# A change to a kernel

A Trainium2 kernel in Tile for eight cores. Each change is traced through the code before it is run; then its result is given, and at the end why.

## The inputs

From the reference program:

~~~python
D_MODEL = 1024
BATCH = 1
SEQ = 512
DEPTH = 4
CHUNK = 64
N_META = 16
N_MIXERS = 3
N_POOL_LAYERS = (DEPTH + 2) // 3
N_DIFF_LAYERS = (DEPTH + 1) // 3
N_CONV_LAYERS = DEPTH // 3
POOL_WINDOWS = (2, 4, 8, 16)
POOL_GROUP = D_MODEL // len(POOL_WINDOWS)
DA_HEADS = 8
DA_HEAD_DIM = D_MODEL // (2 * DA_HEADS)
Q_BLOCK = 128
REL_BUCKETS = 32
REL_MAX_DIST = 128
CONV_WIDTH = 31
FFN_HIDDEN = ((8 * D_MODEL + 3 * 256 - 1) // (3 * 256)) * 256
RMS_EPS = 1e-6
LN_EPS = 1e-5
SUBLN_EPS = 1e-5
kernel_name = 'hybrid_pool_diffattn_conformer_trunk'
_drawn_inputs = setup_float32
def setup_float32(seed: int = 0) -> dict:
    key = jax.random.key(0)
    ks = jax.random.split(key, 32)
    D, F = D_MODEL, FFN_HIDDEN
    return {
        'x': _normal(ks[0], (BATCH, SEQ, D), 1.0),
        'meta_tokens': _normal(ks[1], (N_META, D), 1.0),
        'norm_mix_g': 1.0 + _normal(ks[2], (DEPTH, D), 0.05),
        'norm_ffn_g': 1.0 + _normal(ks[3], (DEPTH, D), 0.05),
        'final_norm_g': 1.0 + _normal(ks[4], (D,), 0.05),
        'rel_bias_table': _normal(ks[5], (REL_BUCKETS, DA_HEADS), 0.5),
        'pool_w': _normal(ks[6], (N_POOL_LAYERS, len(POOL_WINDOWS), POOL_GROUP, POOL_GROUP), POOL_GROUP ** -0.5),
        'pool_b': _normal(ks[7], (N_POOL_LAYERS, D), 0.02),
        'pool_scale': 0.5 + _normal(ks[8], (N_POOL_LAYERS, D), 0.05),
        'attn_w_qkv': _normal(ks[9], (N_DIFF_LAYERS, D, 3 * D), D ** -0.5),
        'attn_w_o': _normal(ks[10], (N_DIFF_LAYERS, D, D), D ** -0.5),
        'attn_lambda_q1': _normal(ks[11], (N_DIFF_LAYERS, DA_HEAD_DIM), 0.1),
        'attn_lambda_k1': _normal(ks[12], (N_DIFF_LAYERS, DA_HEAD_DIM), 0.1),
        'attn_lambda_q2': _normal(ks[13], (N_DIFF_LAYERS, DA_HEAD_DIM), 0.1),
        'attn_lambda_k2': _normal(ks[14], (N_DIFF_LAYERS, DA_HEAD_DIM), 0.1),
        'attn_subln_g': 1.0 + _normal(ks[15], (N_DIFF_LAYERS, 2 * DA_HEAD_DIM), 0.05),
        'conv_w_in': _normal(ks[16], (N_CONV_LAYERS, D, 2 * D), D ** -0.5),
        'conv_b_in': _normal(ks[17], (N_CONV_LAYERS, 2 * D), 0.02),
        'conv_dw_w': _normal(ks[18], (N_CONV_LAYERS, CONV_WIDTH, D), CONV_WIDTH ** -0.5),
        'conv_dw_b': _normal(ks[19], (N_CONV_LAYERS, D), 0.02),
        'conv_ln_g': 1.0 + _normal(ks[20], (N_CONV_LAYERS, D), 0.05),
        'conv_ln_b': _normal(ks[21], (N_CONV_LAYERS, D), 0.02),
        'conv_w_out': _normal(ks[22], (N_CONV_LAYERS, D, D), D ** -0.5),
        'conv_b_out': _normal(ks[23], (N_CONV_LAYERS, D), 0.02),
        'ffn_w_gate': _normal(ks[24], (DEPTH, D, F), D ** -0.5),
        'ffn_w_up': _normal(ks[25], (DEPTH, D, F), D ** -0.5),
        'ffn_w_down': _normal(ks[26], (DEPTH, F, D), F ** -0.5),
    }
def setup_float32(seed=0):
    import zlib
    import numpy as np
    out = dict(_drawn_inputs(seed))
    spreads = {}
    factors = {'conv_b_in': 6.062, 'conv_dw_b': 3.624, 'conv_ln_b': 6.416, 'conv_b_out': 4.35}
    for name, (base, spread) in spreads.items():
        noise = np.random.default_rng([zlib.crc32(name.encode()), seed]).standard_normal(out[name].shape)
        drawn = base * np.exp(spread * noise) if base else spread * noise
        out[name] = __import__('jax').numpy.asarray(drawn.astype(out[name].dtype))
    for name, factor in factors.items():
        out[name] = (out[name] * factor).astype(out[name].dtype)
    return out
def setup_inputs():
    return {k: jnp.asarray(v).astype(jnp.bfloat16) for k, v in setup_float32(0).items()}
~~~

## The kernel

This version passes the check below.

~~~python
import math
import numpy as np
import ml_dtypes
import concourse.bass as bass
from concourse import mybir
AF = mybir.ActivationFunctionType
OP = mybir.AluOpType
AX = mybir.AxisListType
BF = mybir.dt.bfloat16
F32 = mybir.dt.float32
I32 = mybir.dt.int32
GROUPS = [list(range(8))]
EIGHT = ("core_a", "core_b", "hbm")
D = 1024
HID = 352
HP = 384
WINS = (2, 4, 8, 16)
LAM_INIT = 0.8 - 0.6 * math.exp(-0.3)
HALO = 15
LEAD = 3.0
STREAMS = (("A", 18, 0), ("B", 16, 144), ("C", 16, 272), ("D", 16, 400))
KT = [(0, 16), (16, 128), (144, 128), (272, 128), (400, 128)]
A0, A1, A2 = 1.8766170975431378, -1.2521378448162193, 0.3755209388266804
B1, B0 = A1 / A2, A0 / A2
MAGIC = float(0x5F3759DF)
def input_shard_spec():
    return {
        "ffn_w_gate": (None, None, EIGHT),
        "ffn_w_up": (None, None, EIGHT),
        "ffn_w_down": (None, EIGHT, None),
        "rel_bias_table": (None, EIGHT),
        "conv_dw_w": (None, None, EIGHT),
        "conv_dw_b": (None, EIGHT),
        "attn_w_o": (None, EIGHT, None),
    }
def _bucket(rel):
    n = abs(rel)
    off = 16 if rel > 0 else 0
    if n < 8:
        return off + n
    edges = (8, 12, 16, 23, 32, 46, 64, 91)
    return off + 7 + sum(n >= e for e in edges)
def _pool_matrices():
    g1 = np.zeros((8, 80, 5 * 34), np.float32)
    g2 = np.zeros((62, 2, 5, 16), np.float32)
    p3 = np.zeros((8, 33, 4, 18), np.float32)
    for s in range(8):
        a = np.zeros((80, 5, 18), np.float32)
        b = np.zeros((80, 5, 16), np.float32)
        start = max(18 * s - 31, 0)
        for t in range(18):
            g = 18 * s + t
            def row(tok):
                return tok if tok < 16 else 16 + tok - 16 - start
            for w, win in enumerate(WINS):
                cnt = min(g + 1, win)
                for tok in range(g - cnt + 1, g + 1):
                    a[row(tok), w, t] += 1.0 / cnt
                    p3[s, tok - 18 * s + HALO, w, t] += 1.0 / cnt
                a[row(g), w, t] -= 1.0
                p3[s, t + HALO, w, t] -= 1.0
            a[row(g), 4, t] = 1.0
        for t in range(16):
            for w, win in enumerate(WINS):
                for k in range(win):
                    b[49 + t + HALO - k, w, t] += 1.0 / win
                b[49 + t + HALO, w, t] -= 1.0
            b[49 + t + HALO, 4, t] = 1.0
        g1[s, :, :90] = a.reshape(80, 90)
        g1[s, :, 90:] = b.reshape(80, 80)
    for i in range(2):
        for t in range(16):
            r = 31 * i + t + HALO
            for w, win in enumerate(WINS):
                for k in range(win):
                    g2[r - k, i, w, t] += 1.0 / win
                g2[r, i, w, t] -= 1.0
            g2[r, i, 4, t] = 1.0
    return g1.reshape(640, 170), g2.reshape(62, 160), p3.reshape(264, 72)
C_ID, C_J, C_ONE, C_MROW, C_NEG, C_EPS = 0, 128, 256, 384, 512, 576
C_S18, C_S16, C_G2, C_ONE2, C_W = 832, 976, 1104, 1264, 1392
def _consts():
    b16 = ml_dtypes.bfloat16
    g1, g2, p3 = _pool_matrices()
    c = np.zeros((128, C_W), np.float32)
    c[:, C_ID:C_ID + 128] = np.eye(128)
    c[:, C_J:C_J + 128] = np.eye(128)[::-1]
    c[:, C_ONE:C_ONE + 128] = 1.0 / D
    c[0, C_MROW:C_MROW + 64] = 1.0
    c[0, C_NEG:C_NEG + 64] = -1e30
    for i, eps in enumerate((1e-6, 1e-5)):
        hi = np.float32(np.float32(eps).astype(b16))
        c[0, C_EPS + 128 * i:C_EPS + 128 * i + 128] = hi
        c[1, C_EPS + 128 * i:C_EPS + 128 * i + 128] = np.float32(eps) - hi
    for d in range(8):
        c[d, C_S18 + d * 18:C_S18 + (d + 1) * 18] = 1.0
        c[d, C_S16 + d * 16:C_S16 + (d + 1) * 16] = 1.0
    c[0:62, C_G2:C_G2 + 160] = g2
    c[0:2, C_ONE2:C_ONE2 + 128] = 1.0
    oh = np.zeros((32, 656), np.float32)
    for i in range(655):
        oh[_bucket(i - 527), i] = 1.0
    return c.astype(b16), oh.astype(b16), g1.astype(b16), p3.astype(b16)
class Stream:
    pass
def kernel(tc, ins, outs):
    from contextlib import ExitStack
    with ExitStack() as es:
        _body(es, tc, tc.nc, ins, outs[0])
def _body(es, tc, nc, ins, out):
    V, S, P, T = nc.vector, nc.scalar, nc.gpsimd, nc.tensor
    const = es.enter_context(tc.sbuf_pool(name="const", bufs=1))
    wpool = es.enter_context(tc.sbuf_pool(name="weights", bufs=1))
    work = es.enter_context(tc.sbuf_pool(name="work", bufs=1))
    psum = es.enter_context(tc.psum_pool(name="psum", bufs=1))
    def mmtile(name, dtype=F32):
        return psum.tile([128, 512 if dtype == F32 else 1024], dtype, name=name, tag="mm", bufs=8)
    pid = nc.sync.partition_id()
    c_np, oh_np, g1_np, p3_np = _consts()
    c_d = nc.inline_tensor(c_np, name="cc_c")
    oh_d = nc.inline_tensor(oh_np, name="oh_c")
    g1_d = nc.inline_tensor(g1_np, name="g1_c")
    p3_d = nc.inline_tensor(p3_np, name="p3_c")
    wgu = [wpool.tile([128, 8, 2, HP], BF, name=f"wgu{l}", tag=f"wgu{l % 3}") for l in range(3)]
    wd = [wpool.tile([128, 3, D], BF, name=f"wd{l}", tag=f"wd{l % 3}") for l in range(3)]
    wqkv = wpool.tile([128, 8, 384], BF, name="wqkv")
    wo = wpool.tile([128, D], BF, name="wo")
    wcin = wpool.tile([128, 8, 256], BF, name="wcin")
    pw = [wpool.tile([128, 8, 256], BF, name=f"pw{l}") for l in range(2)]
    cst = const.tile([128, C_W], BF, name="cst")
    warm = const.tile([128, 1], F32, name="warm")
    V.memset(warm[:], 0.0)
    x2 = ins["x"][0]
    early = wpool.tile([128, 8, D], BF, name="early", tag="wcout")
    X1, X2 = early[0:80, 0, :], early[0:62, 1, :]
    nc.scalar.dma_start(out=X1[0:16, :], in_=ins["meta_tokens"][:, :])
    S.activation(warm[:], warm[:], AF.Exp)
    xs_a = nc.s_assert_within(pid * 18 - ((pid + 7) >> 3) * 18 - ((pid + 6) >> 3) * 13, 0, 95)
    G1 = const.tile([80, 170], BF, name="G1")
    vecE = const.tile([128, 128], BF, name="vecE")
    vecL = const.tile([128, 128], BF, name="vecL")
    V.memset(vecE[:], 0.0)
    V.memset(vecL[:], 0.0)
    bo8 = const.tile([8, 3, 128], BF, name="bo8")
    rows8 = "l (r p) -> (l r) p"
    nc.sync.dma_start(out=X1[16:49, :], in_=x2[bass.ds(xs_a, 33), :])
    nc.sync.dma_start(out=X1[49:80, :], in_=x2[bass.ds(pid * 16 + 113, 31), :])
    nc.scalar.dma_start(out=cst[:], in_=c_d[:, :])
    nc.sync.dma_start(out=G1[:], in_=g1_d[bass.ds(pid * 80, 80), :])
    for r0, x0 in ((0, 241), (31, 369)):
        nc.sync.dma_start(out=X2[r0:r0 + 31, :], in_=x2[bass.ds(pid * 16 + x0, 31), :])
    nc.sync.dma_start(out=vecE[0:32, :], in_=ins["norm_mix_g"][:, :].rearrange(rows8, p=128))
    nc.sync.dma_start(out=vecE[32:64, :], in_=ins["norm_ffn_g"][:, :].rearrange(rows8, p=128))
    nc.sync.dma_start(out=vecE[64:72, :], in_=ins["final_norm_g"][:].rearrange("(r p) -> r p", p=128))
    nc.sync.dma_start(out=vecE[72:88, :], in_=ins["pool_scale"][:, :].rearrange(rows8, p=128))
    nc.sync.dma_start(out=pw[0][:], in_=ins["pool_w"][0].rearrange("g (k p) d -> p (g k) d", p=128))
    nc.sync.dma_start(out=bo8[:, 0:2, :], in_=ins["pool_b"][:, :].rearrange("l (r p) -> r l p", p=128))
    def ffn_loads(l):
        g = lambda: ins["ffn_w_gate"][l].rearrange("(c p) n -> p c n", p=128)
        u = lambda: ins["ffn_w_up"][l].rearrange("(c p) n -> p c n", p=128)
        d = ins["ffn_w_down"][l]
        yield wgu[l][:, :, 0, 0:HID], g()
        yield wgu[l][:, :, 1, 0:HID], u()
        yield wd[l][:, 0:2, :], d[0:256, :].rearrange("(c p) n -> p c n", p=128)
        yield wd[l][0:96, 2, :], d[256:352, :]
    for l in range(3):
        P.memset(wgu[l][:, :, :, HID:HP], 0.0)
        P.memset(wd[l][96:128, 2, :], 0.0)
    for o, i in ffn_loads(0):
        nc.sync.dma_start(out=o, in_=i)
    for i in range(3):
        nc.sync.dma_start(
            out=wqkv[:, :, 128 * i:128 * i + 128],
            in_=ins["attn_w_qkv"][0][:, bass.ds(pid * 128 + 1024 * i, 128)].rearrange("(c p) n -> p c n", p=128))
    oh = const.tile([32, 656], BF, name="oh")
    nc.sync.dma_start(out=oh[:], in_=oh_d[:, :])
    tab = const.tile([32, 1], BF, name="tab")
    nc.sync.dma_start(out=tab[:], in_=ins["rel_bias_table"][:, :])
    lamv = const.tile([128, 4, 64], BF, name="lamv")
    P3A = const.tile([33, 72], BF, name="P3A")
    def later_loads():
        yield [(lamv[:, i, :], ins["attn_lambda_" + nm][:, :].partition_broadcast(128))
               for i, nm in enumerate(("q1", "k1", "q2", "k2"))]
        yield [(wo[:], ins["attn_w_o"][0]), (vecL[48:49, :], ins["attn_subln_g"][:, :]),
               (vecL[0:8, :], ins["conv_ln_g"][:, :].rearrange(rows8, p=128)),
               (vecL[8:16, :], ins["conv_ln_b"][:, :].rearrange(rows8, p=128)),
               (vecL[16:47, :], ins["conv_dw_w"][0]),
               (vecL[47:48, :], ins["conv_dw_b"][:, :])]
        yield [(bo8[:, 2, :], ins["conv_b_out"][0].rearrange("(r p) -> r p", p=128)),
               (vecL[49:50, :], ins["conv_b_in"][:, bass.ds(pid * 128, 128)]),
               (vecL[50:51, :], ins["conv_b_in"][:, bass.ds(pid * 128 + 1024, 128)])]
        late["vec"] = True
        for x in ffn_loads(1):
            yield [x]
        for i in range(2):
            yield [(wcin[:, :, 128 * i:128 * i + 128],
                    ins["conv_w_in"][0][:, bass.ds(pid * 128 + 1024 * i, 128)].rearrange("(c p) n -> p c n", p=128))]
        wcout = wpool.tile([128, 8, D], BF, name="wcout", tag="wcout")
        late["wcout"] = wcout
        for c in range(0, 8, 2):
            yield [(wcout[:, c:c + 2, :], ins["conv_w_out"][0][128 * c:128 * c + 256, :].rearrange("(c p) n -> p c n", p=128))]
        for x in ffn_loads(2):
            yield [x]
        wgu.append(wpool.tile([128, 8, 2, HP], BF, name="wgu3", tag="wgu0"))
        wd.append(wpool.tile([128, 3, D], BF, name="wd3", tag="wd0"))
        V.memset(wgu[3][:, :, :, HID:HP], 0.0)
        V.memset(wd[3][96:128, 2, :], 0.0)
        yield [(pw[1][:], ins["pool_w"][1].rearrange("g (k p) d -> p (g k) d", p=128)), (P3A[:], p3_d[bass.ds(pid * 33, 33), :])]
        for x in ffn_loads(3):
            yield [x]
    late = {}
    loads = later_loads()
    def pump(ap):
        for k, (o, i) in enumerate(next(loads, [])):
            if k == 0:
                first = o
                while len(first.shape) > 2:
                    first = first[:, 0]
                V.tensor_copy(out=first[0:1, 0:1], in_=ap)
            nc.sync.dma_start(out=o, in_=i)
    ident = cst[:, C_ID:C_ID + 128]
    J = cst[:, C_J:C_J + 128]
    ones = cst[:, C_ONE:C_ONE + 128]
    def rsq(v, shape, tag):
        p, n = shape
        t = [work.tile([128, n], F32, name=f"r{i}_" + tag, tag=f"r{i}_" + tag, bufs=1)[:p, :] for i in range(3)]
        y0, a, b = t
        V.tensor_scalar(out=y0.bitcast(I32), in0=v.bitcast(I32), scalar1=-0.5, scalar2=MAGIC, op0=OP.mult, op1=OP.add)
        V.tensor_tensor(out=a, in0=v, in1=y0, op=OP.mult)
        V.tensor_tensor(out=b, in0=a, in1=y0, op=OP.mult)
        V.scalar_tensor_tensor(out=a, in0=b, scalar=B1, in1=b, op0=OP.add, op1=OP.mult)
        V.scalar_tensor_tensor(out=b, in0=a, scalar=B0, in1=y0, op0=OP.add, op1=OP.mult)
        return b
    gT = const.tile([128, 88], F32, name="gT")
    gL = const.tile([128, 51], F32, name="gL")
    extra = const.tile([128, 8], F32, name="extra")
    lam_neg = const.tile([128, 1], F32, name="lam_neg")
    diag = const.tile([128, 31, 128], BF, name="diag")
    H = const.tile([128, 528], BF, name="H")
    def setup_early():
        tp = mmtile("tpv", BF)
        T.transpose(tp[:, 0:128], vecE[:], ident)
        V.tensor_scalar(out=gT[:, 0:72], in0=tp[:, 0:72], scalar1=A2, scalar2=None, op0=OP.mult)
        V.tensor_copy(out=gT[:, 72:88], in_=tp[:, 72:88])
    def setup_bias():
        gv = const.tile([1, 656], BF, name="gv")
        for a, b in ((0, 512), (512, 656)):
            ps = mmtile("gvps")
            T.matmul(ps[0:1, 0:b - a], tab[:], oh[:, a:b], start=True, stop=True)
            V.tensor_copy(out=gv[:, a:b], in_=ps[0:1, 0:b - a])
        gd = nc.dram_tensor("bias_line", [656], BF)
        nc.sync.dma_start(out=gd[:].unsqueeze(0), in_=gv[:])
        nc.sync.dma_start(out=H[:], in_=bass.AP(gd, 0, [[1, 128], [1, 528]]))
    def setup_late():
        tp = mmtile("tpv", BF)
        T.transpose(tp[:, 0:128], vecL[:], ident)
        V.tensor_copy(out=gL[:], in_=tp[:, 0:51])
        V.tensor_scalar(out=gL[:, 0:8], in0=gL[:, 0:8], scalar1=A2, scalar2=None, op0=OP.mult)
        V.tensor_scalar(out=gL[:, 16:47], in0=gL[:, 16:47], scalar1=0.5, scalar2=None, op0=OP.mult)
        V.tensor_scalar(out=extra[:, 0:1], in0=gL[:, 48:49], scalar1=(1.0 - LAM_INIT) * A2, scalar2=None, op0=OP.mult)
        V.tensor_scalar(out=extra[:, 1:2], in0=gL[:, 50:51], scalar1=0.5, scalar2=None, op0=OP.mult)
        pr = const.tile([128, 2, 64], F32, name="lam_pr")
        sm = const.tile([128, 2], F32, name="lam_sm")
        lv = lamv[:].rearrange("p (a b) d -> p a b d", b=2)
        V.tensor_tensor(out=pr[:], in0=lv[:, :, 0, :], in1=lv[:, :, 1, :], op=OP.mult)
        V.tensor_reduce(out=sm[:], in_=pr[:], axis=AX.X, op=OP.add)
        S.activation(sm[:], sm[:], AF.Exp)
        V.tensor_tensor(out=lam_neg[:], in0=sm[:, 1:2], in1=sm[:, 0:1], op=OP.subtract)
        V.tensor_scalar(out=lam_neg[:], in0=lam_neg[:], scalar1=-LAM_INIT, scalar2=None, op0=OP.add)
    diag_done = [-1]
    def setup_diag(k):
        for j in range(diag_done[0], min(31, diag_done[0] + k)):
            V.tensor_scalar(out=diag[:, j, :], in0=ident, scalar1=gL[:, 16 + j:17 + j], scalar2=None, op0=OP.mult)
            diag_done[0] = j + 1
    streams = []
    for i, (nm, n, t0) in enumerate(STREAMS):
        st = Stream()
        st.i, st.nm, st.n, st.N, st.t0 = i, nm, n, 8 * n, t0
        st.h = const.tile([128, 8 * n], F32, name="h" + nm)
        st.prev = streams[-1] if streams else None
        st.marks = set()
        st.sel = cst[0:8, C_S18:C_S18 + 144] if n == 18 else cst[0:8, C_S16:C_S16 + 128]
        streams.append(st)
    kT = const.tile([128, 528], BF, name="kT")
    Vt = const.tile([128, 5, 128], BF, name="Vt")
    uT = const.tile([128, 30 + 528], BF, name="uT")
    flip = [0]
    def evac(dst, src, scale=None):
        flip[0] ^= 1
        if flip[0]:
            if scale is None:
                S.copy(dst, src)
            else:
                S.mul(dst, src, scale)
        elif scale is None:
            V.tensor_copy(out=dst, in_=src)
        else:
            V.tensor_scalar(out=dst, in0=src, scalar1=scale, scalar2=None, op0=OP.mult)
    def exchange(st, dst, src, gather):
        with tc.collective(replica_groups=GROUPS, shared_outs=[dst], sems=1, stream=st.nm) as cc:
            (recv,) = cc.sems
            if gather:
                inc = cc.remote_dma_broadcast_einops(dst, src, remote_sem=recv,
                                                      repeat="R p f -> S p R f" if gather is True else gather)
            else:
                inc = cc.remote_dma_broadcast_einops(dst, src, remote_sem=recv, rearrange="R p S f -> S p R f")
            cc.wait_inc(recv, inc, acquire=[dst])
    def bcast(cols, n):
        return cols.unsqueeze(2).to_broadcast([128, 8, n])
    def norm(st, gcol, out_ap=None):
        n, N, nm = st.n, st.N, st.nm
        sq = work.tile([128, N], BF, name="sq" + nm, tag="sq" + nm)
        S.activation(sq[:], st.h[:], AF.Square)
        hg = work.tile([128, 8, n], F32, name="hg" + nm, tag="hg" + nm)
        V.tensor_tensor(out=hg[:], in0=st.h[:].rearrange("p (d t) -> p d t", t=n), in1=bcast(gT[:, gcol:gcol + 8], n),
                        op=OP.mult)
        yield 0.0, 0.6
        ss = mmtile("ss")
        T.matmul(ss[:, :n], cst[0:2, C_EPS:C_EPS + 128], cst[0:2, C_ONE2:C_ONE2 + n], start=True, stop=False)
        for d in range(8):
            T.matmul(ss[:, :n], ones, sq[:, d * n:(d + 1) * n], start=False, stop=(d == 7))
        rs = rsq(ss[:, :n], (128, n), nm)
        if out_ap is None:
            xt = work.tile([128, 8, n], BF, name="xs" + nm, tag="xs" + nm)
            out_ap = xt[:]
        V.tensor_tensor(out=out_ap, in0=hg[:], in1=rs.unsqueeze(1).to_broadcast([128, 8, n]), op=OP.mult)
        st.xs = out_ap
        if "ffn0" in st.marks:
            pump(out_ap[0:1, 0, 0:1])
    def norm_gather(st, gcol):
        yield from norm(st, gcol)
        xa = work.tile([128, 8, st.N], BF, name="xa" + st.nm, tag="xa" + st.nm)
        exchange(st, xa[:], st.xs.rearrange("p d t -> p (d t)"), True)
        st.xa = xa[:].rearrange("p r (d t) -> p r d t", t=st.n)
        yield 0.3, 3.6
    def add_h(st, acc):
        V.tensor_tensor(out=st.h[:], in0=st.h[:], in1=acc[:, :st.N], op=OP.add)
    def reduce_into_h(st):
        acc = mmtile("acc")
        for r in range(8):
            T.matmul(acc[:, :st.N], ident, st.rv[:, r, :], start=(r == 0), stop=(r == 7))
        add_h(st, acc)
    def scatter_partials(st, lhs_list, rhs_list, scale):
        n, N, nm = st.n, st.N, st.nm
        snd = work.tile([128, 8, N], BF, name="snd" + nm, tag="snd" + nm)
        sv = snd[:].rearrange("p s (d t) -> p d s t", t=n)
        per = 512 // N
        K = len(rhs_list)
        for d0 in range(0, 8, per):
            nd = min(per, 8 - d0)
            p_ = mmtile("dn")
            for d in range(nd):
                for m in range(K):
                    T.matmul(p_[:, d * N:(d + 1) * N], lhs_list(m, d0 + d), rhs_list[m], start=(m == 0), stop=(m == K - 1))
            evac(sv[:, d0:d0 + nd, :, :], p_[:, :nd * N].rearrange("p (d s t) -> p d s t", d=nd, t=n), scale)
        rcv = work.tile([128, 8, N], BF, name="rcv" + nm, tag="rcv" + nm)
        exchange(st, rcv[:], snd[:], False)
        st.rv = rcv
    def ffn(st, l):
        n, N, nm, xa = st.n, st.N, st.nm, st.xa
        g_, u_ = mmtile("g"), mmtile("u")
        for half, p_ in enumerate((g_, u_)):
            for m in range(3):
                for d in range(8):
                    T.matmul(p_[:, m * N:(m + 1) * N], wgu[l][:, d, half, m * 128:(m + 1) * 128], xa[:, :, d, :],
                             start=(d == 0), stop=(d == 7))
        hid = work.tile([128, 3 * N], BF, name="hid" + nm, tag="hid" + nm)
        th = work.tile([128, 3 * N], F32, name="th" + nm, tag="th" + nm)
        if l < 2:
            S.activation(th[:], g_[:, :3 * N], AF.Tanh, scale=0.5)
            V.scalar_tensor_tensor(out=th[:], in0=th[:], scalar=1.0, in1=g_[:, :3 * N], op0=OP.add, op1=OP.mult)
        else:
            S.activation(th[:], g_[:, :3 * N], AF.Silu)
        V.tensor_tensor(out=hid[:], in0=th[:], in1=u_[:, :3 * N], op=OP.mult)
        pump(hid[0:1, 0:1])
        yield 3.3, 1.6
        scatter_partials(st, lambda m, d: wd[l][:, m, d * 128:(d + 1) * 128],
                         [hid[:, m * N:(m + 1) * N] for m in range(3)], 0.5 if l < 2 else None)
        yield 1.7, 2.8
        reduce_into_h(st)
        yield 0.6, 0.4
    def pool0_norm(g, X, K, PM, W):
        junk = early[0:80, 3 + g, :]
        ssq = work.tile([80, 1], F32, name=f"ssq0{g}")
        S.activation(junk[:K], X, AF.Square, scale=1.0 / 32.0, accum_out=ssq[:K])
        V.tensor_scalar(out=ssq[:K], in0=ssq[:K], scalar1=1e-6, scalar2=None, op0=OP.add)
        rs = rsq(ssq[:K], (K, 1), f"p{g}")
        pm = work.tile([80, 170], BF, name=f"pm{g}")
        V.tensor_scalar(out=pm[:K, :W], in0=PM, scalar1=rs, scalar2=None, op0=OP.mult)
        return pm[:K, :W]
    def pool0(st):
        n, N, nm = st.n, st.N, st.nm
        g, c0 = st.i // 2, (0, 90, 0, 80)[st.i]
        X, PM = (X1, G1) if g == 0 else (X2, cst[0:62, C_G2:C_G2 + 160])
        PS = pms[g]
        pp, acc = mmtile("pp"), mmtile("acc")
        for d in range(8):
            T.matmul(acc[:, d * n:(d + 1) * n], X[:, d * 128:(d + 1) * 128], PM[:, c0 + 4 * n:c0 + 5 * n], start=True, stop=True)
        V.tensor_copy(out=st.h[:], in_=acc[:, :N])
        for d in range(8):
            w = c0 + (d // 2) * n
            T.matmul(pp[:, d * n:(d + 1) * n], X[:, d * 128:(d + 1) * 128], PS[:, w:w + n], start=True, stop=True)
        pl = work.tile([128, 8, n], BF, name="pl" + nm)
        V.tensor_tensor(out=pl[:], in0=pp[:, :N].rearrange("p (d t) -> p d t", t=n), in1=bcast(gT[:, 0:8], n), op=OP.mult)
        yield 0.5, 0.5
        mix = mmtile("mix")
        T.matmul(mix[:, :N], bo8[:, 0, :], st.sel, start=True, stop=False)
        for d in range(8):
            g = d // 2
            for k in range(2):
                T.matmul(mix[:, d * n:(d + 1) * n], pw[0][:, 2 * g + k, (d % 2) * 128:(d % 2) * 128 + 128],
                         pl[:, 2 * g + k, :], start=False, stop=(d == 7 and k == 1))
        add_scaled(st, mix, 72)
        yield 0.5, 0.8
    def add_scaled(st, mix, col):
        t = work.tile([128, 8, st.n], F32, name="ms" + st.nm, tag="hg" + st.nm)
        V.tensor_tensor(out=t[:], in0=mix[:, :st.N].rearrange("p (d t) -> p d t", t=st.n), in1=bcast(gT[:, col:col + 8], st.n),
                        op=OP.mult)
        V.tensor_tensor(out=st.h[:], in0=st.h[:], in1=t[:].rearrange("p d t -> p (d t)"), op=OP.add)
    def qkv(st):
        n, N, t0, nm, xa = st.n, st.N, st.t0, st.nm, st.xa
        st.qT = work.tile([128, N], BF, name="qT" + nm)
        p_ = mmtile("qkv")
        for i in range(3):
            for d in range(8):
                T.matmul(p_[:, i * N:(i + 1) * N], wqkv[:, d, 128 * i:128 * i + 128], xa[:, :, d, :],
                         start=(d == 0), stop=(d == 7))
        vT = work.tile([128, N], BF, name="vT" + nm)
        S.copy(vT[:], p_[:, 2 * N:3 * N])
        V.tensor_copy(out=kT[:, t0:t0 + N], in_=p_[:, N:2 * N])
        S.mul(st.qT[:], p_[:, :N], 0.125)
        st.vT = vT
        st.marks.add("qkv")
        yield 1.7, 0.6
    def attend(st):
        n, N, t0, nm = st.n, st.N, st.t0, st.nm
        tiles = KT[:2] if st.i == 0 else [KT[st.i + 1]]
        nt = len(tiles)
        ssq = work.tile([128, nt], F32, name="ssq" + nm)
        state = []
        for ti, (q0, qn) in enumerate(tiles):
            nk = q0 + qn
            segs = [(0, nk)] if nk <= 512 else [(0, 272), (272, nk)]
            sc = []
            for c in range(2):
                pss = []
                for si, (s0, s1) in enumerate(segs):
                    L = s1 - s0
                    ps = mmtile("sc")[:, 0:L]
                    T.matmul(ps[:qn], st.qT[64 * c:64 * c + 64, q0 - t0:q0 - t0 + qn],
                             kT[64 * c:64 * c + 64, s0:s1], start=True, stop=False)
                    m0 = max(s0, nk - 64)
                    masked = qn == 128 and s1 > m0
                    T.matmul(ps[:qn], J[:, :qn], H[:, 400 - q0 + s0:400 - q0 + s1], start=False, stop=not masked)
                    if masked:
                        T.matmul(ps[:qn, m0 - s0:L], cst[0:1, C_MROW:C_MROW + qn], cst[0:1, C_NEG:C_NEG + s1 - m0],
                                 start=False, stop=True)
                    pss.append(ps)
                sc.append(pss)
            Pc, rc = [], []
            for c in range(2):
                nm_ = work.tile([128, 3], F32, name="negm", tag="negm", bufs=8)
                for si in range(len(segs)):
                    V.tensor_reduce(out=nm_[:qn, si:si + 1], in_=sc[c][si][:qn], axis=AX.X, op=OP.max, negate=True)
                nmax = nm_[:qn, 0:1]
                if len(segs) == 2:
                    V.tensor_tensor(out=nm_[:qn, 2:3], in0=nm_[:qn, 0:1], in1=nm_[:qn, 1:2], op=OP.min)
                    nmax = nm_[:qn, 2:3]
                pr = work.tile([128, 528], BF, name="prob", tag="prob", bufs=8)
                sm = work.tile([128, 4], F32, name="sums", tag="sums", bufs=8)
                for si, (s0, s1) in enumerate(segs):
                    S.activation(pr[:qn, s0:s1], sc[c][si][:qn], AF.Exp, bias=nmax, accum_out=sm[:qn, si:si + 1])
                Pc.append(pr)
                rc.append(sm)
            for c in range(2):
                sm = rc[c]
                tot = sm[:qn, 0:1]
                if len(segs) == 2:
                    V.tensor_tensor(out=sm[:qn, 2:3], in0=sm[:qn, 0:1], in1=sm[:qn, 1:2], op=OP.add)
                    tot = sm[:qn, 2:3]
                rr = sm[:qn, 3:4]
                V.reciprocal(out=rr, in_=tot)
                dg = work.tile([128, 128], BF, name="dg", tag="dg", bufs=8)
                if c == 0:
                    V.tensor_scalar(out=dg[:qn, :qn], in0=ident[:qn, :qn], scalar1=rr, scalar2=None, op0=OP.mult)
                else:
                    V.tensor_scalar(out=dg[:qn, :qn], in0=ident[:qn, :qn], scalar1=rr, scalar2=lam_neg[:qn],
                                    op0=OP.mult, op1=OP.mult)
                rc[c] = dg
            state.append((q0, qn, nk, Pc, rc))
        for ki, (k0, kn) in enumerate(KT):
            if t0 <= k0 < t0 + N:
                tp = mmtile("tpk", BF)
                T.transpose(tp[:kn, 0:128], st.vT[:, k0 - t0:k0 - t0 + kn], ident)
                V.tensor_copy(out=Vt[:kn, ki, :], in_=tp[:kn, 0:128])
        yield 0.6 + 0.25 * st.i, 2.2
        wTs = []
        for ti, (q0, qn, nk, Pc, rc) in enumerate(state):
            kts = [(ki, k0, kn) for ki, (k0, kn) in enumerate(KT) if k0 < nk]
            wT = work.tile([128, 5, 128], BF, name="wT", tag="wT", bufs=4)
            big = mmtile("wtb") if len(kts) > 1 else None
            tgt = mmtile("wt0")
            for ki, k0, kn in kts:
                dst = tgt[:kn, 0:qn] if ki == 0 else big[:kn, (ki - 1) * 128:(ki - 1) * 128 + qn]
                for c in range(2):
                    T.matmul(dst, Pc[c][:qn, k0:k0 + kn], rc[c][:qn, :qn], start=(c == 0), stop=(c == 1))
                if ki == 0:
                    V.tensor_copy(out=wT[:kn, 0, :qn], in_=dst)
            if big is not None:
                nb = len(kts) - 1
                evac(wT[:, 1:1 + nb, :].rearrange("p a b -> p (a b)"), big[:, :nb * 128])
            wTs.append((wT, kts))
        yield 0.3 + 0.15 * st.i, 0.7
        opss = []
        for ti, (q0, qn, nk, Pc, rc) in enumerate(state):
            wT, kts = wTs[ti]
            ops = mmtile("ops")
            for i, (ki, k0, kn) in enumerate(kts):
                T.matmul(ops[:qn, :128], wT[:kn, ki, :qn], Vt[:kn, ki, :], start=(i == 0), stop=(i == len(kts) - 1))
            jk = work.tile([128, 128], BF, name="jk", tag="jk", bufs=2)
            S.activation(jk[:qn], ops[:qn, :128], AF.Square, scale=128.0 ** -0.5, accum_out=ssq[:qn, ti:ti + 1])
            ob = work.tile([128, 128], F32, name="ob", tag="ob", bufs=5)
            V.tensor_copy(out=ob[:qn], in_=ops[:qn, :128])
            opss.append(ob)
        ons = []
        for ti, (q0, qn, nk, Pc, rc) in enumerate(state):
            v1 = ssq[:qn, ti:ti + 1]
            V.tensor_scalar(out=v1, in0=v1, scalar1=1e-5, scalar2=None, op0=OP.add)
            rs = rsq(v1, (qn, 1), f"o{nm}{ti}")
            on = work.tile([128, 128], BF, name="on", tag="on", bufs=5)
            V.tensor_scalar(out=on[:qn], in0=opss[ti][:qn], scalar1=rs, scalar2=None, op0=OP.mult)
            ons.append(on)
        yield 0.3, 2.4
        oT = work.tile([128, N], BF, name="oT" + nm)
        tp = mmtile("tpo", BF)
        for ti, (q0, qn, nk, Pc, rc) in enumerate(state):
            T.transpose(tp[:, q0 - t0:q0 - t0 + qn], ons[ti][:qn, :], ident[:qn, :qn])
        S.mul(oT[:], tp[:, :N], extra[:, 0:1])
        yield 0.1, 0.4
        scatter_partials(st, lambda m, d: wo[:, d * 128:(d + 1) * 128], [oT[:]], None)
        yield 0.6, 3.3
        reduce_into_h(st)
        yield 0.6, 0.4
    def conv(st):
        n, N, t0, nm, xa = st.n, st.N, st.t0, st.nm, st.xa
        if t0 == 0:
            V.memset(uT[:, 0:30], 0.0)
        p_ = mmtile("cag")
        for i in (1, 0):
            for d in range(8):
                T.matmul(p_[:, i * N:(i + 1) * N], wcin[:, d, 128 * i:128 * i + 128], xa[:, :, d, :],
                         start=(d == 0), stop=(d == 7))
        th = work.tile([128, N], F32, name="cth" + nm, tag="f0" + nm)
        ab = work.tile([128, N], F32, name="cab" + nm, tag="f1" + nm)
        S.activation(th[:], p_[:, N:2 * N], AF.Tanh, bias=extra[:, 1:2], scale=0.5)
        S.activation(ab[:], p_[:, 0:N], AF.Identity, bias=gL[:, 49:50])
        V.scalar_tensor_tensor(out=uT[:, 30 + t0:30 + t0 + N], in0=th[:], scalar=1.0, in1=ab[:], op0=OP.add, op1=OP.mult)
        st.marks.add("conv")
        yield 1.1, 1.2
        dw = mmtile("dw")
        for j in range(31):
            T.matmul(dw[:, :N], diag[:, j, :], uT[:, t0 + j:t0 + j + N], start=(j == 0), stop=(j == 30))
        snd = work.tile([128, 8, n], BF, name="csnd" + nm)
        S.activation(snd[:].rearrange("p s t -> p (s t)"), dw[:, :N], AF.Identity, bias=gL[:, 47:48])
        rcv = work.tile([128, 8, n], BF, name="crcv" + nm)
        exchange(st, rcv[:], snd[:], False)
        yield 2.1, 2.3
        mu = mmtile("mu")
        for r in range(8):
            T.matmul(mu[:, :n], ones, rcv[:, r, :], start=(r == 0), stop=(r == 7))
        xc = work.tile([128, 8, n], F32, name="xc" + nm, tag="f0" + nm)
        V.tensor_tensor(out=xc[:], in0=rcv[:], in1=mu[:, :n].unsqueeze(1).to_broadcast([128, 8, n]), op=OP.subtract)
        sq = work.tile([128, 8, n], BF, name="csq" + nm, tag="sq" + nm)
        S.activation(sq[:], xc[:], AF.Square)
        V.tensor_tensor(out=xc[:], in0=xc[:], in1=bcast(gL[:, 0:8], n), op=OP.mult)
        yield 0.3, 0.9
        vr = mmtile("vr")
        T.matmul(vr[:, :n], cst[0:2, C_EPS + 128:C_EPS + 256], cst[0:2, C_ONE2:C_ONE2 + n], start=True, stop=False)
        for r in range(8):
            T.matmul(vr[:, :n], ones, sq[:, r, :], start=False, stop=(r == 7))
        rs = rsq(vr[:, :n], (128, n), nm)
        V.tensor_tensor(out=xc[:], in0=xc[:], in1=rs.unsqueeze(1).to_broadcast([128, 8, n]), op=OP.mult)
        V.tensor_tensor(out=xc[:], in0=xc[:], in1=bcast(gL[:, 8:16], n), op=OP.add)
        z = work.tile([128, 8, n], BF, name="lz" + nm)
        S.activation(z[:], xc[:], AF.Silu)
        yield 0.3, 2.6
        acc = mmtile("acc")
        T.matmul(acc[:, :N], bo8[:, 2, :], st.sel, start=True, stop=False)
        for d in range(8):
            for r in range(8):
                T.matmul(acc[:, d * n:(d + 1) * n], late["wcout"][:, r, d * 128:(d + 1) * 128], z[:, r, :],
                         start=False, stop=(d == 7 and r == 7))
        add_h(st, acc)
        yield 1.7, 0.4
    def pool3(st):
        n, N, nm = st.n, st.N, st.nm
        yh = work.tile([128, 8, HALO + n], BF, name="yh" + nm)
        yield from norm(st, 24, yh[:, :, HALO:])
        hs = work.tile([128, 8, HALO], BF, name="hs" + nm)
        V.tensor_copy(out=hs[:], in_=yh[:, :, n:n + HALO])
        hr = work.tile([128, 9, 8 * HALO], BF, name="hr" + nm)
        st.hr = hr
        exchange(st, hr[:, 1:9, :], hs[:].rearrange("p d t -> p (d t)"), True)
        if st.prev is None:
            V.memset(hr[:, 0, :], 0.0)
        st.marks.add("halo")
        yield 0.3, 4.6
        if st.prev is not None:
            V.tensor_copy(out=hr[:, 0, :], in_=st.prev.hr[:, 8, :])
        K = HALO + n
        PM = P3A if st.i == 0 else cst[0:31, C_G2:C_G2 + 80]
        dpid = nc.vector.partition_id()
        V.tensor_copy(out=yh[:, :, 0:HALO].unsqueeze(1),
                      in_=hr[:, bass.ds(dpid, 1), :].rearrange("p o (d t) -> p o d t", t=HALO))
        yield 0.0, 0.6
        z = work.tile([128, D], BF, name="z3" + nm, tag="snd" + nm)
        for b in range(2):
            zp = mmtile("zp")
            for g in range(2):
                for k in range(2):
                    c = 2 * (2 * b + g) + k
                    T.matmul(zp[:K, 256 * g:256 * g + 256], yh[:, c, :], pw[1][:, c, :], start=(k == 0), stop=(k == 1))
            evac(z[:K, 512 * b:512 * b + 512], zp[:K, :512])
        yield 1.1, 0.7
        mix = mmtile("mix")
        T.matmul(mix[:, :N], bo8[:, 1, :], st.sel, start=True, stop=False)
        for d in range(8):
            w = d // 2
            T.matmul(mix[:, d * n:(d + 1) * n], z[:K, d * 128:(d + 1) * 128], PM[:K, w * n:(w + 1) * n],
                     start=False, stop=(d == 7))
        add_scaled(st, mix, 80)
        yield 0.3, 0.8
    def finish(st):
        n, N, nm = st.n, st.N, st.nm
        yield from norm(st, 64)
        yield 0.3, 2.0
        tp = mmtile("tpf", BF)
        for d in range(8):
            T.transpose(tp[:n, d * 128:(d + 1) * 128], st.xs[:, d, :], ident)
        fs = work.tile([n, D], BF, name="fs" + nm, tag="snd" + nm)
        S.copy(fs[:, 0:512], tp[:n, 0:512])
        V.tensor_copy(out=fs[:, 512:1024], in_=tp[:n, 512:1024])
        o2 = out[0]
        if st.i == 0:
            fr = wpool.tile([n, 8, D], BF, name="fr" + nm, tag="wcout")
            exchange(st, fr[:], fs[:], True)
            nc.sync.dma_start(out=o2[0:2, :], in_=fr[16:18, 0, :])
            nc.sync.dma_start(out=o2[2:128, :].rearrange("(r t) d -> t r d", t=n), in_=fr[:, 1:8, :])
        else:
            fr = work.tile([N, D], BF, name="fr" + nm, tag="rcv" + nm)
            exchange(st, fr[:], fs[:], "R p f -> S (R p) f")
            nc.sync.dma_start(out=o2[st.t0 - 16:st.t0 - 16 + N, :], in_=fr[:])
        yield 0.6, 1.0
    def program(st):
        yield from pool0(st)
        yield from norm_gather(st, 32)
        for l in range(4):
            yield from ffn(st, l)
            st.marks.add(f"ffn{l}")
            if l == 0:
                yield from norm_gather(st, 8)
                yield from qkv(st)
                yield "qkv"
                yield from attend(st)
            elif l == 1:
                yield from norm_gather(st, 16)
                yield "conv"
                yield from conv(st)
            elif l == 2:
                yield "halo"
                yield from pool3(st)
            if l < 3:
                yield from norm_gather(st, 32 + 8 * (l + 1))
        yield from finish(st)
    setup_early()
    pms = [pool0_norm(0, X1, 80, G1[:], 170), pool0_norm(1, X2, 62, cst[0:62, C_G2:C_G2 + 160], 160)]
    progs = {st.i: program(st) for st in streams}
    ready = {st.i: 0.1 * st.i for st in streams}
    done = {st.i: 0.0 for st in streams}
    gate = {}
    now = 0.0
    nstep = 0
    while progs:
        ok = [i for i in progs if i not in gate or i == 0 or gate[i] in streams[i - 1].marks]
        base = min(done[k] for k in progs)
        i = min(ok, key=lambda k: (max(ready[k], now), done[k] - base > LEAD, k))
        try:
            r = next(progs[i])
        except StopIteration:
            del progs[i]
            continue
        if isinstance(r, str):
            gate[i] = r
            continue
        gate.pop(i, None)
        now = max(now, ready[i]) + r[0]
        done[i] += r[0]
        ready[i] = now + r[1]
        nstep += 1
        if nstep == 12:
            setup_bias()
        if "vec" in late and diag_done[0] == -1:
            diag_done[0] = 0
            setup_late()
        elif 0 <= diag_done[0] < 31:
            setup_diag(2)
~~~

## The check

Each version is built for the chip and then run in the instruction-level simulator with its race detector on. The run must end, and the outputs must be finite and agree with the reference within bounds. A version can fail by a data race, a semaphore race, a deadlock, NaN or inf, wrong values, a read of memory that it has not written, or a refusal by the build. The simulator fills memory that was never written with NaN and refuses most reads of bytes that still belong to an earlier tile. Tile gives a tile its slot at its first write; tiles of one tag take their slots in the order in which the code first writes them, while other ready work may be reordered; a deadlock over slots is found when the kernel is built. The race detector takes semaphore waits and drains, with what follows from them, as order. Queue order serves between TensorE's matmuls and transposes, except in the row-tile case below; on another engine it does not order a compute instruction's write after an earlier compute instruction's read, whatever the distance. It also counts as data races, when nothing orders them, two engines on one PSUM bank and 32-partition quadrant, reads included; two matmuls from different row tiles of one tiling mode into one bank and quadrant; and two Pool instructions in which different Q7 cores both read or both write the same 16 partitions, the cores being counted from each operand's start partition. A wait on an engine's compute instruction covers its earlier compute instructions. Most reads of SBUF or PSUM bytes last written under another tensor's name are refused, padding included.

## Change 1, to the kernel above

~~~diff
--- before.py
+++ after.py
@@ -159,26 +159,27 @@
         g = lambda: ins["ffn_w_gate"][l].rearrange("(c p) n -> p c n", p=128)
         u = lambda: ins["ffn_w_up"][l].rearrange("(c p) n -> p c n", p=128)
         d = ins["ffn_w_down"][l]
-        yield wgu[l][:, :, 0, 0:HID], g()
-        yield wgu[l][:, :, 1, 0:HID], u()
-        yield wd[l][:, 0:2, :], d[0:256, :].rearrange("(c p) n -> p c n", p=128)
+        for c in range(0, 8, 4):
+            yield wgu[l][:, c:c + 4, 0, 0:HID], g()[:, c:c + 4, :]
+            yield wgu[l][:, c:c + 4, 1, 0:HID], u()[:, c:c + 4, :]
+        yield wd[l][:, 0, :], d[0:128, :]
+        yield wd[l][:, 1, :], d[128:256, :]
         yield wd[l][0:96, 2, :], d[256:352, :]
     for l in range(3):
         P.memset(wgu[l][:, :, :, HID:HP], 0.0)
         P.memset(wd[l][96:128, 2, :], 0.0)
     for o, i in ffn_loads(0):
         nc.sync.dma_start(out=o, in_=i)
-    for i in range(3):
-        nc.sync.dma_start(
-            out=wqkv[:, :, 128 * i:128 * i + 128],
-            in_=ins["attn_w_qkv"][0][:, bass.ds(pid * 128 + 1024 * i, 128)].rearrange("(c p) n -> p c n", p=128))
     oh = const.tile([32, 656], BF, name="oh")
-    nc.sync.dma_start(out=oh[:], in_=oh_d[:, :])
     tab = const.tile([32, 1], BF, name="tab")
-    nc.sync.dma_start(out=tab[:], in_=ins["rel_bias_table"][:, :])
     lamv = const.tile([128, 4, 64], BF, name="lamv")
     P3A = const.tile([33, 72], BF, name="P3A")
     def later_loads():
+        for i in range(3):
+            yield [(wqkv[:, :, 128 * i:128 * i + 128],
+                    ins["attn_w_qkv"][0][:, bass.ds(pid * 128 + 1024 * i, 128)].rearrange("(c p) n -> p c n", p=128))]
+        yield [(oh[:], oh_d[:, :]), (tab[:], ins["rel_bias_table"][:, :])]
+        late["qkv"] = late["bias"] = True
         yield [(lamv[:, i, :], ins["attn_lambda_" + nm][:, :].partition_broadcast(128))
                for i, nm in enumerate(("q1", "k1", "q2", "k2"))]
         yield [(wo[:], ins["attn_w_o"][0]), (vecL[48:49, :], ins["attn_subln_g"][:, :]),
@@ -192,32 +193,44 @@
         late["vec"] = True
         for x in ffn_loads(1):
             yield [x]
+        late["ffn1"] = True
         for i in range(2):
             yield [(wcin[:, :, 128 * i:128 * i + 128],
                     ins["conv_w_in"][0][:, bass.ds(pid * 128 + 1024 * i, 128)].rearrange("(c p) n -> p c n", p=128))]
         wcout = wpool.tile([128, 8, D], BF, name="wcout", tag="wcout")
+        late["wcin"] = True
+        for c in range(8):
+            yield [(wcout[:, c, :], ins["conv_w_out"][0][128 * c:128 * c + 128, :])]
         late["wcout"] = wcout
-        for c in range(0, 8, 2):
-            yield [(wcout[:, c:c + 2, :], ins["conv_w_out"][0][128 * c:128 * c + 256, :].rearrange("(c p) n -> p c n", p=128))]
         for x in ffn_loads(2):
             yield [x]
+        late["ffn2"] = True
         wgu.append(wpool.tile([128, 8, 2, HP], BF, name="wgu3", tag="wgu0"))
         wd.append(wpool.tile([128, 3, D], BF, name="wd3", tag="wd0"))
         V.memset(wgu[3][:, :, :, HID:HP], 0.0)
         V.memset(wd[3][96:128, 2, :], 0.0)
         yield [(pw[1][:], ins["pool_w"][1].rearrange("g (k p) d -> p (g k) d", p=128)), (P3A[:], p3_d[bass.ds(pid * 33, 33), :])]
+        late["pool"] = True
         for x in ffn_loads(3):
             yield [x]
+        late["ffn3"] = True
     late = {}
+    npump = [0]
     loads = later_loads()
-    def pump(ap):
-        for k, (o, i) in enumerate(next(loads, [])):
-            if k == 0:
-                first = o
-                while len(first.shape) > 2:
-                    first = first[:, 0]
-                V.tensor_copy(out=first[0:1, 0:1], in_=ap)
-            nc.sync.dma_start(out=o, in_=i)
+    def pump(ap, groups=2):
+        npump[0] += 1
+        for _ in range(groups):
+            for o, i in next(loads, []):
+                if ap is not None:
+                    first = o
+                    while len(first.shape) > 2:
+                        first = first[:, 0]
+                    V.tensor_copy(out=first[0:1, 0:1], in_=ap)
+                    ap = None
+                nc.sync.dma_start(out=o, in_=i)
+    def ensure(label):
+        while label not in late:
+            pump(None, 1)
     ident = cst[:, C_ID:C_ID + 128]
     J = cst[:, C_J:C_J + 128]
     ones = cst[:, C_ONE:C_ONE + 128]
@@ -325,7 +338,7 @@
             out_ap = xt[:]
         V.tensor_tensor(out=out_ap, in0=hg[:], in1=rs.unsqueeze(1).to_broadcast([128, 8, n]), op=OP.mult)
         st.xs = out_ap
-        if "ffn0" in st.marks:
+        if npump[0] or st.i == 3:
             pump(out_ap[0:1, 0, 0:1])
     def norm_gather(st, gcol):
         yield from norm(st, gcol)
@@ -357,6 +370,8 @@
         exchange(st, rcv[:], snd[:], False)
         st.rv = rcv
     def ffn(st, l):
+        if l:
+            ensure(f"ffn{l}")
         n, N, nm, xa = st.n, st.N, st.nm, st.xa
         g_, u_ = mmtile("g"), mmtile("u")
         for half, p_ in enumerate((g_, u_)):
@@ -419,6 +434,7 @@
         V.tensor_tensor(out=st.h[:], in0=st.h[:], in1=t[:].rearrange("p d t -> p (d t)"), op=OP.add)
     def qkv(st):
         n, N, t0, nm, xa = st.n, st.N, st.t0, st.nm, st.xa
+        ensure("qkv")
         st.qT = work.tile([128, N], BF, name="qT" + nm)
         p_ = mmtile("qkv")
         for i in range(3):
@@ -543,6 +559,7 @@
         yield 0.6, 0.4
     def conv(st):
         n, N, t0, nm, xa = st.n, st.N, st.t0, st.nm, st.xa
+        ensure("wcin")
         if t0 == 0:
             V.memset(uT[:, 0:30], 0.0)
         p_ = mmtile("cag")
@@ -557,6 +574,7 @@
         V.scalar_tensor_tensor(out=uT[:, 30 + t0:30 + t0 + N], in0=th[:], scalar=1.0, in1=ab[:], op0=OP.add, op1=OP.mult)
         st.marks.add("conv")
         yield 1.1, 1.2
+        setup_diag(31)
         dw = mmtile("dw")
         for j in range(31):
             T.matmul(dw[:, :N], diag[:, j, :], uT[:, t0 + j:t0 + j + N], start=(j == 0), stop=(j == 30))
@@ -584,6 +602,7 @@
         z = work.tile([128, 8, n], BF, name="lz" + nm)
         S.activation(z[:], xc[:], AF.Silu)
         yield 0.3, 2.6
+        ensure("wcout")
         acc = mmtile("acc")
         T.matmul(acc[:, :N], bo8[:, 2, :], st.sel, start=True, stop=False)
         for d in range(8):
@@ -613,6 +632,7 @@
         V.tensor_copy(out=yh[:, :, 0:HALO].unsqueeze(1),
                       in_=hr[:, bass.ds(dpid, 1), :].rearrange("p o (d t) -> p o d t", t=HALO))
         yield 0.0, 0.6
+        ensure("pool")
         z = work.tile([128, D], BF, name="z3" + nm, tag="snd" + nm)
         for b in range(2):
             zp = mmtile("zp")
@@ -662,6 +682,7 @@
                 yield from qkv(st)
                 yield "qkv"
                 yield from attend(st)
+                st.marks.add("attn")
             elif l == 1:
                 yield from norm_gather(st, 16)
                 yield "conv"
@@ -697,10 +718,10 @@
         done[i] += r[0]
         ready[i] = now + r[1]
         nstep += 1
-        if nstep == 12:
+        if late.pop("bias", False):
             setup_bias()
         if "vec" in late and diag_done[0] == -1:
             diag_done[0] = 0
             setup_late()
-        elif 0 <= diag_done[0] < 31:
+        elif 0 <= diag_done[0] < 31 and "attn" in streams[1].marks:
             setup_diag(2)
~~~

### Trace

1. Hunks in order.
 - `ffn_loads` yields four gate/up pieces of [128,4,352] and three `wd` pieces: 7 groups instead of 4.
 - The `wqkv`, `oh` and `tab` loads move from the preamble into `later_loads`.
 - Labels are put into `late` ("qkv", "bias", "ffn1", "wcin", "wcout", "ffn2", "pool", "ffn3"), and `wcout` loads in 8 pieces.
 - `pump` takes two groups and gates only the first; `ensure` pulls groups until a label exists.
 - The norm's pump condition is now `npump[0] or st.i == 3`.
 - `ensure` calls enter `ffn`, `qkv`, `conv` (twice) and `pool3`; `setup_diag(31)` enters `conv`; mark "attn" is added.
 - `setup_bias` is driven by `late.pop("bias", False)`, and the diag drip waits for "attn" on stream B.
 - No pool tag, tile shape or semaphore is added.

2. Load pieces. Do the chunks cover what the old DMAs covered? For `c` = 0 and 4, `wgu[l][:, c:c + 4, 0, 0:HID]` is [128,4,352], and `g()[:, c:c + 4, :]` is [128,4,352]. Chunks 0..3 and 4..7 give all 8. `wd` rows 0:128, 128:256 and 256:352 go to columns 0, 1 and 2 with 128, 128 and 96 partitions. The padding is zeroed by the unchanged memsets, on P for l<3 and on V for `wgu[3]`, `wd[3]`. Coverage is complete.

3. Numbering of `next(loads)`. Groups 1–3 are wqkv, 4 is oh/tab, 5 lamv, 6 wo and the `vecL` rows, 7 bo8 and the rest of `vecL`. Groups 8–14 are ffn1, 15–16 wcin, 17–24 wcout, 25–31 ffn2, 32 pw[1]/P3A, 33–39 ffn3. A label after a yield is set only by the following `next`: "qkv" and "bias" at call 5, "vec" at 8, "ffn1" at 15, "wcin" at 17, "wcout" at 25, "ffn2" at 32, "pool" at 33, "ffn3" at 40.
 Can `ensure` spin for ever? Call 40 runs the generator off its end, after `late["ffn3"] = True`, and `next(loads, [])` returns []. Every label asked for is set. Only "bias" is popped, and no `ensure` asks for it. The loop always ends, at the cost of pulling one group too many.

4. The gate in `pump`. First trip for wqkv: `o` is [128,8,128], `first[:, 0]` makes it [128,128], and `V.tensor_copy(out=first[0:1, 0:1], in_=ap)` is a legal one-element BF copy in SBUF. For `wd[l][:, 0, :]`, `oh` and `wcout[:, c, :]` the AP is already 2-D. `ap = None` then leaves the second group ungated. Does correctness hang on that gate? It only delays; the dependences of the DMA on earlier accesses of its tile are derived from the traced accesses. An ungated DMA into a fresh slot waits for the release as any first write would.

5. `setup_bias`, `setup_late`: is `lam_neg` or `H` read by `attend` before it is written? The schedule uses the yielded numbers and the gates, which are unchanged, so the step order is as before. By hand: A and B pool0 and norm run with `npump` 0 and no pump, C likewise. D's first norm (now 6.1→6.4) has `st.i == 3`: calls 1–2. A ffn0 at 7.4→10.7: calls 3–4. B ffn0 (A's lead is 3.3 > 3, so B goes first) →14.0: calls 5–6, "bias" is set, and after that step `setup_bias` runs. C ffn0 →17.3: calls 7–8, "vec" is set, and `setup_late` runs after it. D ffn0 →20.6: calls 9–10. A's `attend` comes far later.
 So `H`, `lam_neg`, `extra`, `gL` and `wo` are all written in code order before their first read. The loads of `tab` and `oh` (call 4) precede `setup_bias`; all `vecL` rows (calls 6–7) precede `setup_late`, with the memset of `vecL` under them.

6. `qkv`: `ensure("qkv")` precedes the matmuls on `wqkv`; calls 1–3 already have it. Closed by that line.

7. Slots of tag "wgu0"/"wd0". `wgu[3]` and `wd[3]` are first written at call 32. Could that come in code before stream D's reads of `wgu[0]` or `wd[0]`, making V wait on work behind it? Call 10 is at D's ffn0 first step (20.6). Continuing: A's scatter →22.3, B →24.0, C →25.7, A's reduce →26.3, D's scatter →28.0. In these steps no pump runs, since `ffn` pumps only in its first part and the next norms have not reached theirs. All eight reads of slot 0 are traced by call 10, long before 32. No cycle.

8. Slot "wcout": `early` then `wcout` then `fr`. `wcout` is first written at call 17; the last access of `early` is D's pool0 first step at 2.5→3.0. `late["wcout"] = wcout` now comes after all 8 pieces, at call 25; `ensure("wcout")` stands before `late["wcout"][:, r, ...]`, so neither a KeyError nor an unwritten piece is possible. `fr` for stream A is first written in `finish`, where the step order is unchanged, and all `wcout` writes come before A's conv ends. The order early, wcout, fr stands.

9. Ffn layers: `ensure(f"ffn{l}")` runs at the top, before `wgu[l][...]`. For l=3, `wgu.append` runs at call 32, and label "ffn3" comes after call 39's group, so index 3 exists and all pieces are issued. For l=0 the loads are in the preamble. Closed.

10. `conv`: `setup_diag(31)` with `diag_done` -1 would start at j=-1. By step 5 it is set to 0 after C's ffn0, and `setup_late` runs in the same branch. The first conv trip covers `range(done, 31)` whatever the drip left, before the 31 matmuls read `diag[:, j, :]`. Later streams get an empty range. The `in0=ident`, `scalar1=gL[:, 16 + j:17 + j]` form is an existing one, both from partition 0.
 `wcin`: label at call 17, loads 15–16, ensured before the matmuls. `bo8[:, 2, :]` and `conv_b_in` are in group 7, ahead of both.

11. `pool3`: `PM = P3A` is only a name; the reads of `pw[1]` and `PM` follow `ensure("pool")`, and group 32 loads both. `bo8[:, 1, :]` still loads in the preamble.

12. Sync queue: could a load parked on a slot block something it depends on? The bias_line DMAs follow call 6, before any load needing a recycled slot; the `wcout` and `wgu3` loads wait for their slots only on accesses traced earlier (steps 7, 8). Engine neighbours on V gain one-element copies and the diag products, with traced dependences; PSUM use gains no tile.

13. Weighing. No fault was found. The riskiest accesses are `lam_neg` and `H` in stream A's `attend`, whose loads depend on pump counts; calls 5 and 8 in B's and C's ffn0 close them, and call 6 closes `wo`, with the `ensure` lines closing the other late weight tiles. The residue is the builder's scheduling under more DMAs. The forecast is a pass.

Verdict before the run: it passes the check (chance of passing: 90 in 100).

### Result

The version passed the check.

## Why change 1 passed

A near version read memory that it had not written, or went out of bounds:

~~~text
concourse.bass_interp.WorkerFailure: Worker process crashed during simulation: 1 (exit code 1), 2 (exit code 1), 3 (exit code 1), 4 (exit code 1), 5 (exit code 1), 6 (exit code 1), 7 (exit code 1), 8 (exit code 1)
Worker 1 raised RuntimeError: Attempt to read data for sbuf tensor wd1_112 (id: 10) accessed memory that's partially uninitialized
(The other workers' errors are in this exception's `raised`, and on stderr.)
~~~

From that version to this one (the hunks that bear on the fault; 7 others are left out):

~~~diff
--- before.py
+++ after.py
@@ -194,13 +194,16 @@
         for x in ffn_loads(1):
             yield [x]
+        late["ffn1"] = True
         for i in range(2):
             yield [(wcin[:, :, 128 * i:128 * i + 128],
                     ins["conv_w_in"][0][:, bass.ds(pid * 128 + 1024 * i, 128)].rearrange("(c p) n -> p c n", p=128))]
         wcout = wpool.tile([128, 8, D], BF, name="wcout", tag="wcout")
-        late["wcout"] = wcout
+        late["wcin"] = True
         for c in range(8):
             yield [(wcout[:, c, :], ins["conv_w_out"][0][128 * c:128 * c + 128, :])]
+        late["wcout"] = wcout
         for x in ffn_loads(2):
             yield [x]
+        late["ffn2"] = True
         wgu.append(wpool.tile([128, 8, 2, HP], BF, name="wgu3", tag="wgu0"))
         wd.append(wpool.tile([128, 3, D], BF, name="wd3", tag="wd0"))
@@ -208,18 +211,25 @@
         V.memset(wd[3][96:128, 2, :], 0.0)
         yield [(pw[1][:], ins["pool_w"][1].rearrange("g (k p) d -> p (g k) d", p=128)), (P3A[:], p3_d[bass.ds(pid * 33, 33), :])]
+        late["pool"] = True
         for x in ffn_loads(3):
             yield [x]
+        late["ffn3"] = True
     late = {}
     npump = [0]
     loads = later_loads()
-    def pump(ap):
+    def pump(ap, groups=2):
         npump[0] += 1
-        for k, (o, i) in enumerate(next(loads, [])):
-            if k == 0:
-                first = o
-                while len(first.shape) > 2:
-                    first = first[:, 0]
-                V.tensor_copy(out=first[0:1, 0:1], in_=ap)
-            nc.sync.dma_start(out=o, in_=i)
+        for _ in range(groups):
+            for o, i in next(loads, []):
+                if ap is not None:
+                    first = o
+                    while len(first.shape) > 2:
+                        first = first[:, 0]
+                    V.tensor_copy(out=first[0:1, 0:1], in_=ap)
+                    ap = None
+                nc.sync.dma_start(out=o, in_=i)
+    def ensure(label):
+        while label not in late:
+            pump(None, 1)
     ident = cst[:, C_ID:C_ID + 128]
     J = cst[:, C_J:C_J + 128]
@@ -361,4 +371,6 @@
         st.rv = rcv
     def ffn(st, l):
+        if l:
+            ensure(f"ffn{l}")
         n, N, nm, xa = st.n, st.N, st.nm, st.xa
         g_, u_ = mmtile("g"), mmtile("u")
~~~

The riskiest place is `ffn(st, 1)`. Change 1 puts the five `wqkv`, `oh` and `tab` DMAs into `later_loads` as groups 1 to 4 and cuts `ffn_loads(1)` into seven groups, 8 to 14, the last three being `wd[1]`. A matmul traced before its piece has been issued has no write to depend on.

`if l: ensure(f"ffn{l}")` prevents that. `while label not in late: pump(None, 1)` pulls groups until `late["ffn1"]` is set, which happens at call 15, after all seven pieces were issued. `groups=2` also doubles the pull.

The near version lacked the label, the `ensure` call and the second group per pump. Its run stopped on a read of `wd1_112`, "partially uninitialized". The message names the tile, not the reading instruction, but in the printed code only the `wd[l][:, m, ...]` matmuls in `scatter_partials` for layer 1 read `wd[1]`, so one of them was traced before all three pieces had been issued. The memset of `wd[l][96:128, 2, :]` alone already makes such a tile partly written.

The rule comes from the check and the message: no matmul may read memory never written. In the kernel before the change, fewer, larger groups kept the pump ahead of the layer. The chip was not run.

The trace in hindsight. The forecast was right. Steps 3 and 9 decided it: the labels are set only by the `next` after the last piece, and `ensure(f"ffn{l}")` stands before the reads. The recounted group numbers 1 to 39 and label calls 5, 8, 15, 17, 25, 32, 33, 40 hold.

Step 5 is false in "A's lead is 3.3 > 3, so B goes first": at 10.7 stream A was not ready until 12.3, so B's key of 10.7 won; the lead decides only from 14.0.

Step 7 is false in "All eight reads of slot 0 are traced by call 10": the `wd[0]` reads come in the four scatter steps, ending at 28.0. No pump runs between, so they still precede call 32.

The pass settles the doubt about scheduling more DMAs in the simulator.

To carry over. When loads are cut into more groups and pulled on demand, check for each reader that a label set after the last piece is forced before the first read, rather than trusting the number of pulls to stay ahead.
